# A modulated transformer block followed by two mixed-attention layers

A Trainium2 kernel in Tile, and a series of changes to it. Each change is traced through the code, then its result is given.

The kernel takes 256 tokens of width 2048 through a first block with adaptive modulation, indexer-selected attention and a gated feed-forward part, then through two layers whose heads are `fox`, `mla` and `diff`. Projections are a list of `Step` objects: a weight tile arrives under tag `raw`, `high` rounds it to F32R on ScalarE, `low` forms the remainder on VectorE, and TensorE multiplies both parts. Per-head work runs as Python generators on three lanes, each with PSUM tiles "a" and "b" and scratch tags of its own. `Side.spawn` counts the open jobs of a group, and `pick` starts a job only when every group named in its `after` stands at zero. Most large activations share SBUF tags with one slot each, so a tile's first write waits for the last readers of the earlier holder, and semaphores are generated from the recorded tile accesses.

## The inputs

The reference program's inputs, by name, type and shape:

~~~text
x: float32 [1, 256, 2048]
c: float32 [1, 2048]
positions: int32 [1, 256]
w_ada: float32 [1, 2048, 12288]
b_ada: float32 [1, 12288]
norm1_g: float32 [1, 2048]
w_in: float32 [1, 2048, 5456]
sb_norm_g: float32 [1, 1024]
dsa_norm_g: float32 [1, 1024]
w_out: float32 [1, 2048, 2048]
norm2_g: float32 [1, 2048]
w_up: float32 [1, 2048, 11008]
conv_w: float32 [1, 3, 11008]
conv_b: float32 [1, 11008]
w_down: float32 [1, 5504, 2048]
final_norm_g: float32 [2048]
norm_g_2: float32 [2, 2048]
w_in_2: float32 [2, 2048, 6726]
b_forget_2: float32 [2, 6]
mla_q_norm_g_2: float32 [2, 512]
w_uq_2: float32 [2, 512, 1152]
mla_kv_norm_g_2: float32 [2, 256]
w_ukv_2: float32 [2, 256, 1536]
lambda_q1_2: float32 [2, 64]
lambda_k1_2: float32 [2, 64]
lambda_q2_2: float32 [2, 64]
lambda_k2_2: float32 [2, 64]
diff_subln_g_2: float32 [2, 128]
rel_bias_2: float32 [32, 4]
w_out_2: float32 [2, 2048, 2048]
final_norm_g_2: float32 [2048]
~~~

## The kernel

This version passes the check below. Parts that the changes do not touch are left out, as marked.

~~~python
import math
from collections import deque
import numpy as np
import concourse.bass as bass
import concourse.tile as tile
from concourse import mybir
from concourse._compat import with_exitstack
F32 = mybir.dt.float32
F32R = mybir.dt.float32r
I32 = mybir.dt.int32
AF = mybir.ActivationFunctionType
ALU = mybir.AluOpType
AX = mybir.AxisListType
D = 2048
T = 256
P = 128
KD = D // P
D_FF = 5504
NFF = D_FF // P
FF_CHUNKS = ((0, 15), (15, 14), (29, 14))
TOPK = 64
NIN1 = 5456
EPS = 1e-6
NEG = -1e30
MARK = -3e38
BIG = 3e38
A_H, B_H, C_H = 6, 6, 4
IN_SIZES = (768, 768, 768, 6, 768, 512, 256, 64, 768, 512, 512, 512, 512)
IN_OFF = [0]
# ... lines 30 to 32 left out
COLUMNS = (
# ... lines 34 to 36 left out
TWO_PI = 2.0 * math.pi
LN_SET = "natural_log_exp_and_others"
CST = {}
LANES = 3
RAW, AHEAD, HIGH_AHEAD = 7, 4, 3
GAP = {"diff": 2, "sb": 1}
ADA_FIFO = 3
ADA_PARTS = (0, 1, 2, 4, 8, 12, 16)
ADA_ENGINES = "TTTPTTPPPTTTTT"
ADA_STEPS = ((0, 6, 8), (6, 17, 16), (17, 31, 16), (31, 46, 16), (46, 88, 60))
ADA_EXTRA = 11
ADA_FFN_STEPS = ((2, 26, 21), (80, 230, 32))
IN_PASSES = ((0, 8, 0, 1, ""), (0, 8, 1, 2, ""), (8, 22, 0, 2, ""), (0, 22, 2, 4, "put"), (0, 17, 4, 8, "put"),
             (0, 5, 8, 12, "put"), (17, 22, 4, 8, "put"), (5, 10, 8, 12, "put"), (0, 5, 12, 16, "put"), (5, 10, 12, 16, "put"), (10, 17, 8, 16, "put"), (17, 22, 8, 16, "put"))
IN_WIDE = 8
FF_TWICE = (0, 1, 3, 4, 7, 9, 10, 12, 13, 16, 18, 22, 24)
FF_PARTS = (0, 8, 16)
H2_TILES = (0, 4, 5, 8)
LEAD_IN, LEAD_FF = 4, 9
T5_AT = 180
def _t5_bucket(rel):
    n = np.abs(rel)
    base = np.where(rel > 0, 16, 0)
    edges = (8, 12, 16, 23, 32, 46, 64, 91)
    large = 7 + sum((n >= e).astype(np.int64) for e in edges)
    return base + np.where(n < 8, n, large)
def _constants():
    cols = []
    def put(name, a):
        full = np.zeros((P, a.shape[1]), np.float32)
        full[: a.shape[0]] = a
# ... lines 68 to 107 left out
class Lane:
    def __init__(self, psum, pool, n):
        self.psum, self.pool, self.n = psum, pool, n
    def ps(self, which, shape):
        return self.psum.tile(shape, F32, tag=f"l{self.n}{which}", name=f"l{self.n}{which}")
    def sb(self, tag, shape, dt=F32):
        return self.pool.tile(shape, dt, tag=f"l{self.n}_{tag}", name=f"l{self.n}_{tag}")
class Side:
    def __init__(self, lanes):
        self.lanes = lanes
        self.run = [None] * len(lanes)
# ... lines 119 to 124 left out
        self.open = {}
    def spawn(self, group, fn, after=()):
        self.open[group] = self.open.get(group, 0) + 1
        if group == "ada":
            self.wait.appendleft((group, fn, after))
        else:
            self.wait.append((group, fn, after))
    def pick(self, n):
        for j, (group, fn, after) in enumerate(self.wait):
            if self.tick >= self.next.get(group, 0) and not any(self.open.get(a, 0) for a in after):
                self.next[group] = self.tick + GAP.get(group, 0)
# ... lines 136 to 149 left out
    def advance(self):
        starts = 0
        self.tick += 1
        for n in range(len(self.lanes)):
            while self.run[n] is not None or (starts < 1 and n not in self.shut and self.pick(n)):
                starts += self.fresh
                self.fresh = 0
                if self.resume(n):
                    break
    def close(self, *lanes):
        self.shut = lanes
        while any(self.run[n] is not None for n in lanes):
# ... lines 162 to 174 left out
    def drain_all(self):
        while any(r is not None for r in self.run) or self.wait:
            self.advance()
            self.late()
class Step:
    __slots__ = ("parts", "mm", "post", "pre", "delay", "ada", "prep")
    def __init__(self, parts, mm, post=None, pre=None, delay=0, prep=None):
        self.parts, self.mm, self.post, self.pre, self.delay, self.ada, self.prep = parts, mm, post, pre, delay, 0, prep
# ... lines 183 to 190 left out
        def prep():
            for st in steps:
                if st.prep:
                    st.prep()
# ... lines 195 to 203 left out
def kernel_body(ctx, tc, I, out, plan):
    nc = tc.nc
    cst = I["constants"]
    PE, ACT, DVE = nc.tensor, nc.scalar, nc.vector
    cp = ctx.enter_context(tc.tile_pool(name="cp", bufs=1))
    sp = ctx.enter_context(tc.tile_pool(name="sp", bufs=1))
    wp = ctx.enter_context(tc.tile_pool(name="wp", bufs=1))
    lp = ctx.enter_context(tc.tile_pool(name="lp", bufs=1))
    dp = ctx.enter_context(tc.tile_pool(name="dp", bufs=1, space=bass.MemoryType.DRAM))
    pp = ctx.enter_context(tc.tile_pool(name="pp", bufs=1, space=bass.MemoryType.PSUM))
    ctx.enter_context(tc.manual_schedule())
    side = Side([Lane(pp, lp, n) for n in range(LANES)])
    XT = cp.tile([P, KD, T], F32, name="XT")
    def slot(tag, name):
        return sp.tile([P, 2, T], F32, tag=tag if isinstance(tag, str) else f"s{tag}", name=name)
    class Act:
        def __init__(self, letter, first=0, shift=0):
            self.letter, self.first, self.shift, self.t = letter, first, shift, {}
        def both(self, k):
            if k not in self.t:
                tag = f"{self.letter}{k // 2 - self.first + self.shift}{'hl'[k % 2]}"
                self.t[k] = sp.tile([P, 2, T], F32R, tag=tag, name=tag)
            return self.t[k]
        def H(self, k):
            return self.both(k)[:, 0, :]
        def L(self, k):
            return self.both(k)[:, 1, :]
    def b2(t, n=2):
        return t.unsqueeze(1).broadcast_to([t.shape[0], n, t.shape[1]])
    def ring(name, shape=(P, 2, T)):
        return lp.tile(list(shape), F32, tag="w", bufs=3, name=name)
    def const(name, tag=None, rows=P, eng=nc.gpsimd):
        o, n = CST[name]
        t = cp.tile([P, n], F32, tag=tag or f"c_{name}", name=f"c_{name}")
        eng.dma_start(t[:rows], cst[:rows, o : o + n])
        return t
    crow = [sp.tile([P, 1024], F32, tag="x0", name="crow"), cp.tile([P, 1024], F32, tag="k4", name="crow")]
    for h in range(2):
        ACT.dma_start(crow[h][:1], I["c"][:, 1024 * h : 1024 * (h + 1)])
    ccol = cp.tile([P, KD], F32, name="ccol")
    ACT.dma_start(ccol, I["columns"][:, :KD])
    ACT.preload_act_table_set("silu_and_others")
    ident = const("ident")
    freq = const("freq")
    ones = cp.tile([P, P], F32, name="ones")
    DVE.memset(ones, 1.0)
    kcol = cp.tile([P, 4], F32, name="kcol")
    DVE.memset(kcol[:, 0:1], 1.0)
    DVE.memset(kcol[:, 1:2], math.pi / 2)
    DVE.memset(kcol[:, 2:3], EPS)
    ONE, HALFPI, EPSC = kcol[:, 0:1], kcol[:, 1:2], kcol[:, 2:3]
    def split(dst, src, scale=None):
        h, l = dst
        ACT.activation(h, src, AF.Copy) if scale is None else ACT.activation(h, src, AF.Identity, scale=scale)
        if scale is None:
            DVE.tensor_tensor(l, src, h.bitcast(F32), ALU.subtract)
        else:
            DVE.scalar_tensor_tensor(l, src, scale, h.bitcast(F32), op0=ALU.mult, op1=ALU.subtract)
    def rsqrt(L, dst, ms, n, pre=None, w=T):
        er = L.sb("t1" if w == T else "rs1", [P, 2, w])
        e, r = er[:, 0], er[:, 1]
        if pre is not None:
            t = L.sb("t3", [P, w])
            DVE.tensor_tensor(t, ms, pre, ALU.mult)
            ms = t
        ACT.activation(r, ms, AF.Ln, scale=1.0 / n, bias=EPSC)
        DVE.tensor_scalar(e, ms, -0.5 / n, -0.5 * EPS, op0=ALU.mult, op1=ALU.add)
        ACT.activation(r, r, AF.Exp, scale=-0.5)
        DVE.tensor_tensor(e, e, r, ALU.mult)
        DVE.tensor_tensor(e, e, r, ALU.mult)
        DVE.scalar_tensor_tensor(dst, e, 1.5, r, op0=ALU.add, op1=ALU.mult)
    PC = cp.tile([P, sum(n for _, n in COLUMNS) - KD], F32, name="PC")
    nc.gpsimd.dma_start(PC, I["columns"][:, KD:])
    pcol = {name: sum(w for _, w in COLUMNS[1:j]) for j, (name, _) in enumerate(COLUMNS)}
    def col(name, j, n=1):
        o = pcol[name] + j
        return PC[:, o : o + n]
    for j in range(0, KD, 4):
        nc.sync.dma_start(XT[:, j : j + 4, :], I["x"][:, j : j + 4, :])
    posi = sp.tile([P, T], I32, tag="m3l", name="posi")
    nc.gpsimd.dma_start(posi, bass.AP(tensor=I["positions"].tensor, offset=I["positions"].offset, ap=[[0, P], [1, T]]))
    MOD = cp.tile([P, 96], F32, name="MOD")
    csil = cp.tile([P, KD], F32, name="csil")
    CROW = cp.tile([P, D], F32, name="CROW")
    SUMS = cp.tile([P, 2, 8, 2], F32, name="SUMS")
    crows = []
    def c_rows():
        for j in range(4):
            ps = side.lanes[j % 2].ps("ab"[j // 2], [P, 512])
            PE.matmul(ps, ones[:1], crow[j // 2][:1, 512 * (j % 2) : 512 * (j % 2 + 1)], start=True, stop=True)
            crows.append(ps)
# ... lines 295 to 298 left out
    taken = 0
    def fetch(dst, parts):
        nonlocal taken
        n = sum(kc * w for kc, w, _ in parts)
# ... lines 303 to 306 left out
    BLOCKS = [(f"k{k0}", k0 * P, D + k0 * P, (k1 - k0) * P) for k0, k1 in zip(ADA_PARTS, ADA_PARTS[1:])]
# ... lines 308 to 310 left out
    def ada_columns(b):
        return [(h, j) for j in range(b[3] // P) for h in range(2)]
# ... lines 313 to 343 left out
    def ada_on_pe(L, blk):
# ... lines 345 to 354 left out
        yield from ada_finish(L, blk, acc)
    def ada_eat(most=9):
        while most and ada_fifo and ada_fifo[0][3] + 1 <= ada["tick"]:
            most -= 1
            (blk, engine), k, raw, _ = ada_fifo[0]
            if engine == "P":
                if ada["busy"] is None and k == 0:
                    ada["busy"] = blk
                    side.spawn("ada", lambda L: ada_on_pe(L, blk))
                return
            ada_fifo.popleft()
            h, j, g = k
            DVE.tensor_tensor_reduce(raw, raw, CROW[:, 1024 * g : 1024 * (g + 1)], 1.0, 0.0, ALU.mult, ALU.add, SUMS[:, h, j, g : g + 1])
            nj = blk[3] // P
            if k == (1, nj - 1, 1):
                dst, bias = (ada_view(t, blk[1] // P, blk[2] // P, nj) for t in (MOD, col("b_ada", 0, 96)))
                DVE.tensor_tensor(dst, SUMS[:, :, :nj, 0], bias, ALU.add)
                DVE.tensor_tensor(dst, dst, SUMS[:, :, :nj, 1], ALU.add)
                ada_done.add(blk[0])
    def ada_raw():
        ada["taken"] += 1
        if ada["taken"] > 4:
            return wp.tile([P, 1024], F32, tag="raw", bufs=RAW, name="ada")
        tag, n = ("wl", 3) if ada["taken"] < 4 else ("wh", HIGH_AHEAD + 1)
        return wp.tile([P, 1024], F32, tag=tag, bufs=n, name="ada")
# ... lines 380 to 392 left out
    def ada_tick(n):
# ... lines 394 to 396 left out
        ada_fetch(n)
    def ada_until(*blocks):
        while any(b not in ada_done for b in blocks):
            due = any(p[0][0] in blocks for p in ada_plan)
            ada_tick(2 if due and ada["credit"] <= 0 else 0)
            side.late()
    def mod(part, m):
        return MOD[:, part * 16 + m : part * 16 + m + 1]
    steps = []
    def mm_feature(ps, act, ks, n, first, last):
        blocks = [(m, min(P, n - m * P)) for m in range((n + P - 1) // P)]
        def go(wh, wl):
# ... lines 409 to 416 left out
        return go
    def mm_halves(ps, act, ks, first, last):
        def go(wh, wl):
            order = [(j, m) for m in range(2) for j in range(len(ks))] if last else [(j, m) for j in range(len(ks)) for m in range(2)]
# ... lines 421 to 425 left out
        return go
    def mm_token(ps, act, ks, n, first, last):
        def go(wh, wl):
            for j, k in enumerate(ks):
# ... lines 430 to 436 left out
    def unit(loads, n, ks, act, evac, token=False, pre=None, kc=4, koff=0, pre_at=0, delay=0, halves=None):
        ps = [None]
        pieces = [ks[i : i + kc] for i in range(0, len(ks), kc)]
        for i, pk in enumerate(pieces):
# ... lines 441 to 448 left out
            def mm(wh, wl, first=first, core=core):
                if first and halves:
                    ps[0] = [pp.tile([P, 2, T], F32, tag=tag, bufs=2 if tag == "mm" else 1, name=tag) for tag in halves]
                elif first:
                    ps[0] = pp.tile([P, 2, T], F32, tag="mm", bufs=2, name="mm")
                core(wh, wl)
            steps.append(Step(parts, mm, (lambda: evac(ps[0])) if last else None, pre if i == pre_at else None, delay))
    def mat(name, c0, n, row=0):
        return [(0, n, name, row, c0)]
    G = {}
    HALF = (Act("m", 0, 4), Act("a", 0, 0))
    MIX, H2 = Act("m"), Act("a")
    free = deque()
    def mix_pair(i):
        for k in (2 * i, 2 * i + 1):
            if k not in MIX.t:
                MIX.t[k] = sp.tile([P, 2, T], F32R, tag=free.popleft(), name=f"mix{k}")
    RS1 = cp.tile([P, T], F32, tag="RSa", name="RS1")
    a1 = cp.tile([P, KD], F32, name="a1")
    acc = cp.tile([P, 2, T], F32, tag="sq1", name="sqacc")
    def start_x():
        ps = side.lanes[-1].ps("b", [P, T])
        ada["tick"] += 1
        for j in range(4):
            x = [XT[:, 4 * j + 2 * h : 4 * j + 2 * h + 2, :] for h in range(2)]
            sq, more = ring("sq"), slot(f"a{5 + j % 2}h", "more")
            ACT.activation(sq, x[0], AF.Square)
            c_silu(j)
            DVE.tensor_tensor(more, x[1], x[1], ALU.mult)
            DVE.tensor_tensor(sq, sq, more, ALU.add)
            for m in range(2):
                PE.matmul(ps, ones, sq[:, m], start=j == 0 and m == 0, stop=j == 3 and m == 1)
        return ps
    def keep_busy(L, which, n, rhs=None):
        ps = L.ps(which, [P, T])
        for _ in range(n):
            PE.matmul(ps, ones, XT[:, 0, :] if rhs is None else rhs, start=True, stop=True)
# ... lines 486 to 491 left out
    def rope_tables():
# ... lines 493 to 515 left out
        yield
    def h_tile(act, k, RS, a, sh, pool=False):
        t = ring("ht", (P, T))
        if pool:
            nc.gpsimd.tensor_tensor(t, XT[:, k, :], RS, ALU.mult)
            nc.gpsimd.tensor_scalar(t, t, a[:, k : k + 1], None, op0=ALU.mult)
        else:
            DVE.scalar_tensor_tensor(t, XT[:, k, :], a[:, k : k + 1], RS, op0=ALU.mult, op1=ALU.mult)
        b = mod(sh, k)
        ACT.activation(act.H(k), t, AF.Identity, bias=b)
        DVE.scalar_tensor_tensor(act.L(k), t, b, act.H(k).bitcast(F32), op0=ALU.add, op1=ALU.subtract)
    def acol(dst, lo, n, part, gname):
        DVE.scalar_tensor_tensor(dst[:, lo : lo + n], MOD[:, part * 16 + lo : part * 16 + lo + n], 1.0, col(gname, lo, n), op0=ALU.add, op1=ALU.mult)
    perm1 = cp.tile([P, 2 * P], F32, tag="k3", name="perm1")
    causal = cp.tile([P, T], F32, name="causal")
    sbk = cp.tile([P, 512], F32, tag="k2", name="sbk")
    NTRI, STNEG, NONE_ = (sbk[:, j * P : (j + 1) * P] for j in range(3))
    DUPI, DUPX = (perm1[:, j * P : (j + 1) * P] for j in range(2))
    SDS = [(j + 16) % 32 for j in range(32)]
    SIX = [(j + 8) % 16 if j < 16 else j for j in range(32)]
    COSD, COSI, SIND, SINI = COS1[:, 0, :], COS1[:, 1, :], SIN1[:, 0, :], SIN1[:, 1, :]
    xn = slot("a4h", "xn")
    def late_consts():
        DVE.memset(NONE_, -1.0)
        for t, nm in ((perm1, "perm1"), (causal, "causal"), (NTRI, "ntri"), (STNEG, "stneg")):
            o, n = CST[nm]
            ACT.dma_start(t, cst[:, o : o + n])
            yield
    def first_tile(k):
        x = xn[:, k, :]
        v = ring("hv", (P, T))
        a, b = a1[:, k : k + 1], mod(0, k)
        ACT.activation(HALF[0].H(k), x, AF.Identity, bias=b, scale=a)
        DVE.tensor_scalar(v, x, a, b, op0=ALU.mult, op1=ALU.add)
        DVE.tensor_tensor(HALF[0].L(k), v, HALF[0].H(k).bitcast(F32), ALU.subtract)
# ... lines 551 to 554 left out
    S = {}
    W_IN = ("w_in", 0)
    def rope_tile(L, s, perm, R, cos, sin, nt=2):
# ... lines 558 to 561 left out
        else:
# ... lines 563 to 565 left out
            yield True
        DVE.tensor_tensor(t[:R, :nt], src, b2(sin[:R], nt), ALU.mult)
        DVE.tensor_tensor(s[:R, :nt], s[:R, :nt], b2(cos[:R], nt), ALU.mult)
        DVE.tensor_tensor(s[:R, :nt], s[:R, :nt], t[:R, :nt], ALU.add)
        yield
    def rope_dup(L, dst, s, dup, pdup, cos, sin):
        ps = L.ps("a", [P, 2, T])
        PE.matmul(ps[:, 0, :], dup[:64], s[:64, :], start=True, stop=True)
        PE.matmul(ps[:, 1, :], pdup[:64], s[:64, :], start=True, stop=True)
        yield True
        t = L.sb("t1", [P, 2, T])
        DVE.tensor_tensor(t[:, 0], ps[:, 0, :], cos, ALU.mult)
        DVE.tensor_tensor(t[:, 1], ps[:, 1, :], sin, ALU.mult)
        DVE.tensor_tensor(dst, t[:, 0], t[:, 1], ALU.add)
        yield
    kix = cp.tile([P, T], F32, tag="kdup", name="kix")
    wix = cp.tile([P, 2, 16], F32, name="wix")
    vds = cp.tile([P, 2, P], F32, tag="vds", name="vds")
    selm = cp.tile([P, 3, P], F32, tag="selm", name="selm")
    def small1(L):
        s = S["small"]
        yield from rope_dup(L, kix, s[:, 0, :], DUPI, DUPX, COSI, SINI)
        ps = L.ps("b", [P, 2, 16])
        for tt in range(2):
            PE.transpose(ps[:, tt, :], s[64:80, 0, tt * P : (tt + 1) * P], ident[64:80, 64:80])
        yield True
        DVE.tensor_scalar(wix, ps, 2.0**-5, None, op0=ALU.mult)
        yield
    def vds_tok(L):
        ps = L.ps("b", [P, 2, P])
        for tt in range(2):
            PE.transpose(ps[:, tt, :], S["kvds"][:, 1, tt * P : (tt + 1) * P], ident)
        yield True
        ACT.copy(vds, ps)
        yield
    def indexer(L, qt):
        n = P * (qt + 1)
        sc = L.sb("t3", [P, 384])[:, :n]
        tsl = slice(qt * P, (qt + 1) * P)
        for g in range(4):
            ps = [L.ps("ab"[j], [P, 2, T]) for j in range(2)]
            for m in range(2):
                for j in range(2):
                    po = 64 * j
                    PE.matmul(ps[j][:, m, :n], S[f"qix{g}"][po : po + 64, m, tsl], kix[po : po + 64, :n], start=True, stop=True)
            yield True
            for j in range(2):
                r = L.sb("t1", [P, 2, T])
                ACT.activation(r[:, :, :n], ps[j][:, :, :n], AF.Relu)
                for m in range(2):
                    hd = 4 * g + 2 * m + j
                    w = wix[:, qt, hd : hd + 1]
                    if hd == 0:
                        DVE.tensor_scalar(sc, r[:, m, :n], w, None, op0=ALU.mult)
                    else:
                        DVE.scalar_tensor_tensor(sc, r[:, m, :n], w, sc, op0=ALU.mult, op1=ALU.add)
            yield
        msk = causal[:, T - n :]
        DVE.tensor_tensor(sc, sc, msk, ALU.add)
        m8 = L.sb("m8", [P, 8])
        for r in range(TOPK // 8):
            DVE.max(m8, sc)
            DVE.match_replace(sc, m8, sc, MARK)
            if r % 2:
                yield
        o = selm[:, 0, :] if qt == 0 else selm[:, 1:3, :].rearrange("p a b -> p (a b)")
        DVE.tensor_scalar(o, sc, -2e38, NEG, op0=ALU.is_gt, op1=ALU.mult)
        DVE.tensor_tensor(o, o, msk, ALU.min)
        yield
    QS = ((0, P), (P, 3 * P))
    def softmax(L, z, Pt, masks, scale, tag=""):
        mx = L.sb("mx" + tag, [P, 2])
        sm = L.sb("sm" + tag, [P, 2])
        for qt, (a, b) in enumerate(QS):
            DVE.tensor_tensor_reduce(Pt[:, a:b], z[:, a:b], masks[qt], -scale, BIG, ALU.add, ALU.min, mx[:, qt : qt + 1])
        for qt, (a, b) in enumerate(QS):
            ACT.activation(Pt[:, a:b], Pt[:, a:b], AF.Exp, bias=mx[:, qt : qt + 1], scale=-1.0, accum_out=sm[:, qt : qt + 1])
        rc = L.sb("rc" + tag, [P, 2])
        DVE.reciprocal(rc, sm)
        return rc
    def scores(z, pairs):
        for qt, (a, b) in enumerate(QS):
            for x, (q, k) in enumerate(pairs):
                PE.matmul(z[:, a:b], q[:, qt * P : (qt + 1) * P], k[:, : b - a], start=x == 0, stop=x == len(pairs) - 1)
    def pv(L, Pt, v):
        pt = L.ps("a", [P, 3, P])
        for j in range(3):
            PE.transpose(pt[:, j, :], Pt[:, j * P : (j + 1) * P], ident)
        yield True
        PT = L.sb("t2", [P, 3, P])
        ACT.copy(PT, pt)
        yield
        o = L.ps("b", [P, T])
        PE.matmul(o[:, 0:P], v(0), PT[:, 0, :], start=True, stop=True)
        PE.matmul(o[:, P:T], v(0), PT[:, 1, :], start=True, stop=False)
        PE.matmul(o[:, P:T], v(1), PT[:, 2, :], start=False, stop=True)
        yield True
        return o
    def merge(L, o, idx, g, acc, first):
        mix_pair(idx // 2)
        ACT.activation(MIX.H(idx), o, AF.Identity, scale=g)
        DVE.scalar_tensor_tensor(MIX.L(idx), o, g, MIX.H(idx).bitcast(F32), op0=ALU.mult, op1=ALU.subtract)
        sq = L.sb("t1", [P, 2, T])
        ACT.activation(sq[:, 0], o, AF.Square)
        if first:
            DVE.tensor_copy(acc, sq[:, 0])
        else:
            DVE.tensor_tensor(acc, acc, sq[:, 0], ALU.add)
    sqo = cp.tile([P, 2, T], F32, tag="sqq", name="sqo")
    sqd, sqs = sqo[:, 0], sqo[:, 1]
    RSd = cp.tile([P, T], F32, tag="RSb", name="RSd")
    RSs = cp.tile([P, T], F32, tag="RSc", name="RSs")
    done = {"d": 0, "s": 0}
    def rs_o(L, acc, dst):
        ps = L.ps("b", [P, T])
        PE.matmul(ps, ones, acc, start=True, stop=True)
        yield True
        rsqrt(L, dst, ps, 1024)
        yield
    def dsa_head(L, h):
        z = L.ps("a", [P, 384])
        s = S[f"qds{h // 2}"]
        scores(z, [(s[:, h % 2, :], S["kvds"][:, 0, :])])
        yield True
        Pt = L.sb("t3", [P, 384])
        sel = selm.rearrange("p a b -> p (a b)")
        rc = softmax(L, z, Pt, (sel[:, 0:P], sel[:, P:]), P**-0.5)
        for qt, (a, b) in enumerate(QS):
            DVE.tensor_scalar(Pt[:, a:b], Pt[:, a:b], rc[:, qt : qt + 1], None, op0=ALU.mult)
        yield
        yield
        o = yield from pv(L, Pt, lambda tt: vds[:, tt, :])
        if done["d"] == 0:
            free.extend([f"m{j}{x}" for j in range(4) for x in "hl"])
        merge(L, o, 8 + h, col("dsa_norm_g", h), sqd, done["d"] == 0)
        done["d"] += 1
        done[h] = 1
        if done.get(h ^ 1):
            free.append(f"s{1 + h // 2}")
# ... lines 705 to 738 left out
    def in_evac(name, i, first, last, how, scale=None, then=None):
        R = 80 if name == "small" else P
# ... lines 741 to 753 left out
    def rope_now(name, perm, R, cos, sin, nt=2):
        def go():
            s, t = S[name][:R, :nt], ring("rot")[:R, :nt]
            DVE.stream_shuffle(t, s, perm)
            DVE.tensor_tensor(t, t, b2(sin[:R], nt), ALU.mult)
            DVE.tensor_tensor(s, s, b2(cos[:R], nt), ALU.mult)
            DVE.tensor_tensor(s, s, t, ALU.add)
        return go
    def h_part(L, lo, n):
        acol(a1, lo, n, 1, "norm1_g")
        yield
        for k in range(lo, lo + n):
            h_tile(HALF[k // 8], k, RS1, a1, 0)
            yield
    def after_qix():
        for qt in (1, 0):
            side.spawn("idx", lambda L, qt=qt: indexer(L, qt), after=("rix",))
    def after_qds():
        for h in range(8):
            side.spawn("dsa", lambda L, h=h: dsa_head(L, h), after=("rds", "idx"))
        side.spawn("rsd", lambda L: rs_o(L, sqd, RSd), after=("dsa",))
    def kvds_job():
        rope_now("kvds", SDS, 32, COSD, SIND, nt=1)()
        side.spawn("rds", vds_tok)
    def both(*fs):
        def go():
            for f in fs:
                f()
        return go
    class Whole:
        both = staticmethod(lambda k: HALF[k // 8].both(k))
        H = staticmethod(lambda k: HALF[k // 8].H(k))
        L = staticmethod(lambda k: HALF[k // 8].L(k))
    units = []
    def u(*args, **kw):
        units.append((args, kw))
# ... lines 790 to 807 left out
    BANK_ALL = [("mm", 2), ("mm", 2)] + [(f"l{n}{x}", 1) for n in range(LANES) for x in "ab"]
    open_at = []
    def in_unit(n, k0, k1, how, bank, held, kc=4):
# ... lines 811 to 813 left out
        R = min(w, P)
# ... lines 815 to 819 left out
        def prep():
            ps[0] = pp.tile([P, 2, T], F32, tag=bank[0], bufs=bank[1], name=bank[0])
            if how == "put":
                ACT.copy(ps[0][:R], S[name][:R] if nt == 2 else b2(S[name][:R, 0, :]))
# ... lines 824 to 829 left out
                def extra(wh, k=ks[0]):
                    PE.matmul(ps[0][:R, 1, :], wh[:, 0, :R], Whole.H(k), start=False, stop=True, skip_group_check=True)
# ... lines 832 to 871 left out
    a2 = cp.tile([P, KD], F32, name="a2")
    def add_sq(acc, src, u, scale=None):
        sq = ring("sq")
        if scale is None:
            ACT.activation(sq, src, AF.Square)
        else:
            for j in range(2):
                ACT.activation(sq[:, j], src[:, j], AF.Square, scale=scale[j])
        if u == 0:
            nc.gpsimd.tensor_copy(acc, sq)
        else:
            nc.gpsimd.tensor_tensor(acc, acc, sq, ALU.add)
    def wout_evac(u, RS, last):
        def ev(ps):
# ... lines 886 to 888 left out
            if late:
                sq = side.lanes[8 - u].sb("t1", [P, 2, T])
                G["lastsq"] = G.get("lastsq", []) + [sq]
            for j in range(2):
                DVE.scalar_tensor_tensor(t[:, j], ps[:, j, :], mod(2, 2 * u + j), RS, op0=ALU.mult, op1=ALU.mult)
                if late:
                    DVE.tensor_tensor(x[:, j], x[:, j], t[:, j], ALU.add)
                    ACT.activation(sq[:, j], x[:, j], AF.Square)
            if not late:
                DVE.tensor_tensor(x, x, t, ALU.add)
                if last:
                    add_sq(sq1, x, u)
                if last and u == 5:
                    ada_until(*norm2_blocks(*FF_PARTS[:2]))
                    acol(a2, 0, FF_PARTS[1], 4, "norm2_g")
                    G["xa"] = [slot(f"m{6 + j // 2}{'hl'[j % 2]}", "xa") for j in range(4)]
                    for k in range(FF_PARTS[1]):
                        ACT.activation(G["xa"][k // 2][:, k % 2], XT[:, k, :], AF.Copy, scale=a2[:, k : k + 1])
        return ev
    def norm2_blocks(k0, k1):
        return [f"n{k}" for k in range(k0, k1, 4)]
    def norm2():
        flush()
        side.close(1)
        L = side.lanes[0]
        RS2 = G["RS2"] = cp.tile([P, T], F32, tag="RSa", name="RS2")
        ps = L.ps("b", [P, T])
        for x, q in enumerate([sq1[:, 0], sq1[:, 1]] + [sq[:, j] for sq in G["lastsq"] for j in range(2)]):
            PE.matmul(ps, ones, q, start=x == 0, stop=x == 5)
        keep_busy(L, "a", 5)
        rsqrt(L, RS2, ps, D)
        keep_busy(L, "a", 1, RS2)
        h2_tiles(*H2_TILES[:2])
    def h2_tiles(lo, hi):
        for k in range(lo, hi):
            t = ring("ht", (P, T))
            (nc.gpsimd if k % 2 else DVE).tensor_tensor(t, G["xa"][k // 2][:, k % 2], G["RS2"], ALU.mult)
            ACT.activation(H2.H(k), t, AF.Identity, bias=mod(3, k))
            DVE.scalar_tensor_tensor(H2.L(k), t, mod(3, k), H2.H(k).bitcast(F32), op0=ALU.add, op1=ALU.subtract)
    def wout_start(groups, half):
        if half:
            ada_until("b4", "b5")
        side.drain(*groups)
    def h2_rest(L, k0, k1):
        acol(a2, k0, k1 - k0, 4, "norm2_g")
        yield
        for k in range(k0, k1):
            h_tile(H2, k, G["RS2"], a2, 3, pool=k % 2 == 1)
            yield
    W_OUT = ("w_out", 0)
# ... lines 939 to 945 left out
    W_UP, W_DOWN = ("w_up", 0), ("w_down", 0)
    partial = {}
    BANKS = (("mm", "mm"), ("l1a", "l1b"))
    banks = iter(n % 2 for n in range(1000))
    def fold(dst, ps, more=False):
        for m in range(2):
            a = dst[:, m, :]
# ... lines 953 to 993 left out
    fgn = cp.tile([P, KD], F32, name="fgn")
    sq2 = cp.tile([P, 2, T], F32, tag="sq2", name="sq2")
# ... lines 996 to 1014 left out
    def up_unit(pair, k0, k1, evac, pre=None):
        unit([(0, P, W_UP, 0, pair * P), (P, P, W_UP, 0, D_FF + pair * P)], 256,
             list(range(k0, k1)), H2, evac, pre=pre, halves=BANKS[next(banks)])
# ... lines 1018 to 1031 left out
    def opened():
        side.shut = ()
    XA = [Act("a"), Act("a")]
    for c, (f0, nf) in enumerate(FF_CHUNKS):
        GV = Act("m")
# ... lines 1037 to 1049 left out
    rsx = cp.tile([P, 2], F32, name="rsx")
    rsk = cp.tile([P, 2], F32, name="rsk")
    def block2_consts():
        rp = cp.tile([P, 2 * T], F32, tag="k2", name="rope2")
        nc.gpsimd.dma_start(rp, cst[:, CST["rope2"][0] : CST["rope2"][0] + 2 * T])
        G["cosb"], G["sinb"] = rp[:, :T], rp[:, T:]
        pm = cp.tile([P, 4 * P], F32, tag="k3", name="perm2")
# ... lines 1057 to 1059 left out
        oh = sp.tile([P, 384], F32, tag="s8", name="oh")
        nc.gpsimd.dma_start(oh[:32], cst[:32, CST["onehot"][0] : CST["onehot"][0] + 384])
        rb = cp.tile([P, 4], F32, name="rb")
        nc.gpsimd.dma_start(rb[:32], I["rel_bias_2"])
        bf = cp.tile([P, 2], F32, name="bf")
        nc.gpsimd.dma_start(bf[64:70], I["b_forget_2"].rearrange("l h -> h l"))
        G["bf"] = bf
        lam = sp.tile([P, 8, 64], F32, tag="s9", name="lamin")
# ... lines 1068 to 1071 left out
    def t5_job(L):
# ... lines 1073 to 1075 left out
        d = cp.tile([P, 2, 2], F32, name="lamd")
# ... lines 1077 to 1080 left out
        G["lamd"] = d
        yield
        dt = dp.tile([4, P, 384], F32, name="t5d")
        ps = L.ps("a", [P, 384])
        PE.matmul(ps[:4], G["rb"][:32, :], G["oh"][:32], start=True, stop=True)
        yield True
        f = L.sb("t2", [P, 384])
        DVE.tensor_copy(f[:4], ps[:4])
        dr = dp.tile([4, 384], F32, name="t5r")
        nc.gpsimd.dma_start(dr, f[:4])
        for _ in range(3):
            yield
        nc.gpsimd.dma_start(dt, bass.AP(tensor=dr.tensor, offset=dr.offset, ap=[[384, 4], [0, P], [1, 384]]))
        for _ in range(3):
            yield
        t5 = cp.tile([P, 4, T], F32, tag="k4", name="t5")
        for h in range(4):
            nc.gpsimd.dma_start(t5[:, h, :], bass.AP(tensor=dt.tensor, offset=dt.offset + h * P * 384 + 127, ap=[[383, P], [1, T]]))
        for _ in range(4):
            yield
        DVE.tensor_tensor(t5, t5, b2(G["chunk"], 4), ALU.add)
        G["t5"] = t5
        yield
    def rs_cols(L, RS, dst, hold=0):
        for _ in range(hold):
            yield
        ps = L.ps("b", [P, 2, P])
        for tt in range(2):
            PE.transpose(ps[:, tt, :], RS[:, tt * P : (tt + 1) * P], ident)
        yield True
        DVE.tensor_copy(dst, ps[:, :, 0])
        yield
    def first_rs(L):
# ... lines 1114 to 1117 left out
        r1 = cp.tile([P, T], F32, tag="RSb", name="r1")
# ... lines 1119 to 1122 left out
        r2 = cp.tile([P, T], F32, tag="RSc", name="r2")
        RSX = G["rsx"] = cp.tile([P, T], F32, tag="RSa", name="RSX")
# ... lines 1125 to 1129 left out
    def second_x(L, r1):
# ... lines 1131 to 1134 left out
        e = cp.tile([P, 2, 2], F32, name="lame")
        ACT.activation(e, G["lamd"], AF.Exp)
        nl = cp.tile([P, 2], F32, name="lamv")
        gl = cp.tile([P, 2], F32, name="gl")
# ... lines 1139 to 1144 left out
    def layer_rs(L):
# ... lines 1146 to 1148 left out
        RSX = G["rsx"]
# ... lines 1150 to 1152 left out
    def layer(l):
        S2 = {}
        W = ("w_in_2", l)
        WO = ("w_out_2", l)
        WUQ = ("w_uq_2", l)
        WUKV = ("w_ukv_2", l)
        last = l == 1
        kd = list(range(KD))
        def need_rs():
            side.drain("rsx")
        def fm_evac(name, i, RS, scale=None, then=None, nt=2, R=P, need=False):
            def ev(ps):
                if need:
# ... lines 1166 to 1175 left out
        def tm_evac(name, i, rcol, then=None):
            def ev(ps):
                side.drain("rsc")
                s = S2[name] = slot(i, name)
                for tt in range(2):
                    ACT.activation(s[:, tt], ps[:, tt, :], AF.Copy, scale=rcol[:, tt : tt + 1])
                if then:
                    then(s)
            return ev
        RSX = lambda: G["rsx"]
        def small2(s):
            S2["krd"] = cp.tile([P, T], F32, tag="kdup", name="krd")
            S2["cq"] = cp.tile([P, 2, 6], F32, tag="cq", name="cq")
            ncum = S2["ncum"] = cp.tile([P, T], F32, tag="vds", name="ncum")
            cq = S2["cq"]
            def kr(L):
                yield from rope_dup(L, S2["krd"], s[:, 0, :], G["dupi"], G["dupb"], G["cosb"], G["sinb"])
            def af(L):
                r = slice(64, 70)
                x = L.sb("t1", [P, T])
                e = L.sb("t3", [P, T])
                c = L.sb("t2", [P, T])
                DVE.tensor_scalar(x[r], s[r, 0, :], G["bf"][r, l : l + 1], None, op0=ALU.add)
                ACT.activation(e[r], x[r], AF.Abs)
                ACT.activation(e[r], e[r], AF.Exp, scale=-1.0)
                ACT.activation(e[r], e[r], AF.Ln, bias=ONE[r])
                DVE.scalar_tensor_tensor(e[r], x[r], 0.0, e[r], op0=ALU.min, op1=ALU.subtract)
                DVE.memset(x[r], 1.0)
                DVE.tensor_tensor_scan(c[r], x[r], e[r], 0.0, ALU.mult, ALU.add)
                DVE.tensor_scalar(ncum[r], c[r], -1.0, None, op0=ALU.mult)
                S2["nd"] = dp.tile([6, T], F32, name=f"nd{l}")
                nc.gpsimd.dma_start(S2["nd"], ncum[r])
                yield
                ps = L.ps("b", [P, 2, 8])
                for tt in range(2):
                    PE.transpose(ps[:, tt, :6], c[r, tt * P : (tt + 1) * P], ident[r, r])
                yield True
                DVE.tensor_copy(cq, ps[:, :, :6])
                yield
            side.spawn("sm2", kr)
            side.spawn("sm2", af)
        def normalise(Pt, rc):
            for qt, (a, b) in enumerate(QS):
                DVE.tensor_scalar(Pt[:, a:b], Pt[:, a:b], rc[:, qt : qt + 1], None, op0=ALU.mult)
        def fox(L, h):
            q, k = S2[f"aq{h // 2}"], S2[f"ak{h // 2}"][:, h % 2, :]
            v = S2[f"av{h // 2}"]
            M = L.sb("t2", [P, 384])
            nd = S2["nd"]
            nc.gpsimd.dma_start(M[:, P:], bass.AP(tensor=nd.tensor, offset=nd.offset + h * T, ap=[[0, P], [1, T]]))
            yield
            z = L.ps("a", [P, 384])
            scores(z, [(q[:, h % 2, :], k)])
            yield True
            cq = S2["cq"]
            DVE.scalar_tensor_tensor(M[:, :P], M[:, P : 2 * P], cq[:, 0, h : h + 1], causal[:, P:], op0=ALU.add, op1=ALU.add)
            DVE.scalar_tensor_tensor(M[:, P:], M[:, P:], cq[:, 1, h : h + 1], causal, op0=ALU.add, op1=ALU.add)
            Pt = L.sb("t3", [P, 384])
            rc = softmax(L, z, Pt, (M[:, :P], M[:, P:]), 1.0)
            normalise(Pt, rc)
            yield
            yield
            o = yield from pv(L, Pt, lambda tt: v[:, tt, (h % 2) * P : (h % 2 + 1) * P])
            ACT.copy(q[:, h % 2, :], o)
        def mla(L, h):
            qn, kn = S2[f"qn{h // 2}"], S2[f"kn{h // 2}"][:, h % 2, :]
            v = S2[f"bv{h // 2}"]
            po = slice(64 * (h % 2), 64 * (h % 2) + 64)
            qr = S2[f"qr{h // 4}"][po, (h // 2) % 2, :]
            z = L.ps("a", [P, 384])
            scores(z, [(qn[:, h % 2, :], kn), (qr, S2["krd"][po])])
            yield True
            Pt = L.sb("t3", [P, 384])
            ch = G["chunk"]
            rc = softmax(L, z, Pt, (ch[:, P:], ch), 192.0**-0.5)
            normalise(Pt, rc)
            yield
            yield
            o = yield from pv(L, Pt, lambda tt: v[:, tt, (h % 2) * P : (h % 2 + 1) * P])
            ACT.copy(qn[:, h % 2, :], o)
        def diff(L, h):
            q, k = S2[f"dq{h // 2}"], S2[f"dk{h // 2}"]
            v = S2[f"dv{h // 2}"]
            zs = []
            for j in range(2):
                z = L.ps("ab"[j], [P, 384])
                po = slice(64 * j, 64 * j + 64)
                scores(z, [(q[po, h % 2, :], k[po, h % 2, :])])
                zs.append(z)
            yield True
            t5 = G["t5"][:, h, :]
            P1 = L.sb("t3", [P, 384])
            P2 = L.sb("t2", [P, 384])
            r1 = softmax(L, zs[0], P1, (t5[:, P:], t5), 1.0)
            yield
# ... lines 1271 to 1289 left out
        H, CQ, M = XA[l], Act("m", 0, 5), Act("m")
        R = {}
# ... lines 1292 to 1299 left out
            def then_a(s, j=j):
                for h in (2 * j, 2 * j + 1):
                    side.spawn("fox", lambda L, h=h: fox(L, h), after=("sm2",))
# ... lines 1303 to 1308 left out
            def then_c(s, j=j):
                for h in (2 * j, 2 * j + 1):
                    side.spawn("diff", lambda L, h=h: diff(L, h), after=("x2",))
# ... lines 1312 to 1335 left out
        def lora_start():
            side.drain("x2")
            side.open["kv"] = 1
            R["rs", 2] = cp.tile([P, T], F32, tag="RSb", name="RSQ")
            R["rs", 1] = cp.tile([P, T], F32, tag="RSc", name="RSK")
            R["acc", 2] = cp.tile([P, 2, T], F32, tag="sqq", name="sqq")
            R["acc", 1] = cp.tile([P, 2, T], F32, tag="sq2", name="sqk")
            R["x0"] = sp.tile([P, 4, T], F32, tag="x0", name="cq")
# ... lines 1344 to 1348 left out
        GATES = [(O_AG, "aq", 0, j) for j in range(3)] + [(O_BG, "qn", 6, j) for j in range(3)] + [(O_DG, "dq", 12, j) for j in range(2)]
        WHERE = (11, lambda: R["x1"][:, 0:2, :], lambda: R["x1"][:, 2:4, :], 10, 8, 9, 11, 10)
        def gate(i):
# ... lines 1352 to 1363 left out
            def pre():
                if i == 1:
                    side.drain("lora")
                    R["x1"] = sp.tile([P, 4, T], F32, tag="x0", name="gates")
# ... lines 1368 to 1373 left out
        def wait_lora():
            flush()
            side.drain("lora")
        def rs_of(nu):
            return lambda: R["rs", nu]
        for j in range(3):
            unit([(0, P, WUQ, 0, 384 * j), (P, P, WUQ, 0, 384 * j + 192)], 256, list(range(2, 6)), CQ,
                 fm_evac(f"qn{j}", 5 + j, rs_of(2)), pre=wait_lora if j == 0 else None, koff=2)
        def rope_b(name, nt=2):
            return lambda s: side.spawn("rb", lambda L: rope_tile(L, S2[name], G["pb"], P, G["cosb"], G["sinb"], nt=nt))
# ... lines 1384 to 1399 left out
        def wait_gates():
            flush()
            side.drain("gate")
# ... lines 1403 to 1413 left out
        else:
            fin = {}
            def fin_evac(u):
# ... lines 1417 to 1428 left out
                return ev
            pres = {0: wait_gates, 7: lambda: ACT.preload_act_table_set(LN_SET)}
            for u_ in range(8):
                unit(mat(WO, 256 * u_, 256), 256, kd, M, fin_evac(u_), pre=pres.get(u_))
            def finish():
                L = side.lanes[0]
# ... lines 1435 to 1446 left out
    ada_before = [b[0] for b in BLOCKS if b[0][0] == "k"] + ["b4", "b5"] + norm2_blocks(*FF_PARTS[:2])
    def spread(lo, hi, count):
        for x in range(count):
            steps[lo + x * (hi - lo) // count].ada += 1
# ... lines 1451 to 1470 left out
    N = len(steps)
    def prep(j):
        if j < N and steps[j].prep:
            steps[j].prep()
    def load(j):
        if 0 <= j < N:
            st = steps[j]
            w = wp.tile([P, 4 * T], F32, tag="raw", bufs=RAW, name="raw")
            fetch(w, st.parts)
            bufs[j] = w
    def high(j):
        if 0 <= j < N:
            st = steps[j]
            w = bufs[j]
            wh = wp.tile([P, 4, T], F32R, tag="wh", bufs=HIGH_AHEAD + 1, name="wh")
            for a, h in st.views(w, wh):
                ACT.activation(h, a, AF.Copy)
            bufs[j] = (w, wh)
    def low(j):
        if 0 <= j < N:
            st = steps[j]
            w, wh = bufs[j]
            wl = wp.tile([P, 4, T], F32R, tag="wl", bufs=3, name="wl")
            for (a, h), (_, l) in zip(st.views(w, wh), st.views(w, wl)):
                DVE.tensor_tensor(l, a, h.bitcast(F32), ALU.subtract)
            bufs[j] = (wh, wl)
# ... lines 1497 to 1504 left out
    c_rows()
    ms = start_x()
    ACT.preload_act_table_set(LN_SET)
    keep_busy(side.lanes[-1], "a", 4)
    ada_eat(3)
    rsqrt(side.lanes[-1], RS1, ms, D)
    keep_busy(side.lanes[-1], "a", 4, RS1)
    ada_eat(1)
    acol(a1, 0, 1, 1, "norm1_g")
    high(0)
    DVE.tensor_tensor(xn[:, 0], XT[:, 0, :], RS1, ALU.mult)
    first_tile(0)
    low(0)
    DVE.tensor_tensor(xn[:, 1], XT[:, 1, :], RS1, ALU.mult)
    prep(0)
    for j in range(1, HIGH_AHEAD):
        high(j)
    low(1)
    second_tile()
# ... lines 1524 to 1560 left out
WEIGHTS = ("w_ada", "w_in", "w_out", "w_up", "w_down", "w_in_2", "w_uq_2", "w_ukv_2", "w_out_2")
AS_THEY_ARE = ("c", "positions", "b_forget_2", "lambda_q1_2", "lambda_k1_2", "lambda_q2_2", "lambda_k2_2", "rel_bias_2")
def layout(inputs):
# ... lines 1564 to 1570 left out
    return a
def lay_weights(dst, inputs, plan):
    full = {n: np.asarray(inputs[n]) for n in WEIGHTS}
    end = 0
# ... lines 1575 to 1587 left out
def kernel(**inputs):
# ... lines 1589 to 1592 left out
    for name, a in layout(inputs).items():
        arrays[f"in_{name}_dram"] = a
        aps[name] = nc.dram_tensor(f"in_{name}_dram", a.shape, mybir.dt.from_np(a.dtype), kind="ExternalInput").ap()
    out = nc.dram_tensor("out_0_dram", (P, KD, T), F32, kind="ExternalOutput").ap()
# ... lines 1597 to 1603 left out
~~~

## The check

Each version is built for the chip and then run in the instruction-level simulator with its race detector on. The run must end, and the outputs must be finite and agree with the reference within bounds. A version can fail by a data race (a PSUM bank conflict among them), a semaphore race, a deadlock, NaN or inf, wrong values, a read of memory that it has not written, or a refusal by the build. The simulator fills memory that was never written with NaN and refuses most reads of bytes that still belong to an earlier tile. Tile gives a tile its slot at its first write; tiles of one tag take their slots in the order in which the code first writes them, while other ready work may be reordered; a deadlock over slots is found when the kernel is built.

## Change 1, to the kernel above

~~~diff
--- before.py
+++ after.py
@@ -1203,8 +1203,6 @@
                 DVE.memset(x[r], 1.0)
                 DVE.tensor_tensor_scan(c[r], x[r], e[r], 0.0, ALU.mult, ALU.add)
                 DVE.tensor_scalar(ncum[r], c[r], -1.0, None, op0=ALU.mult)
-                S2["nd"] = dp.tile([6, T], F32, name=f"nd{l}")
-                nc.gpsimd.dma_start(S2["nd"], ncum[r])
                 yield
                 ps = L.ps("b", [P, 2, 8])
                 for tt in range(2):
@@ -1220,16 +1218,15 @@
         def fox(L, h):
             q, k = S2[f"aq{h // 2}"], S2[f"ak{h // 2}"][:, h % 2, :]
             v = S2[f"av{h // 2}"]
-            M = L.sb("t2", [P, 384])
-            nd = S2["nd"]
-            nc.gpsimd.dma_start(M[:, P:], bass.AP(tensor=nd.tensor, offset=nd.offset + h * T, ap=[[0, P], [1, T]]))
-            yield
             z = L.ps("a", [P, 384])
+            n = L.ps("b", [P, T])
+            PE.matmul(n, ident[64:70, 64 + h : 65 + h].broadcast_to([6, P]), S2["ncum"][64:70], start=True, stop=True)
             scores(z, [(q[:, h % 2, :], k)])
             yield True
+            M = L.sb("t2", [P, 384])
             cq = S2["cq"]
-            DVE.scalar_tensor_tensor(M[:, :P], M[:, P : 2 * P], cq[:, 0, h : h + 1], causal[:, P:], op0=ALU.add, op1=ALU.add)
-            DVE.scalar_tensor_tensor(M[:, P:], M[:, P:], cq[:, 1, h : h + 1], causal, op0=ALU.add, op1=ALU.add)
+            DVE.scalar_tensor_tensor(M[:, :P], n[:, :P], cq[:, 0, h : h + 1], causal[:, P:], op0=ALU.add, op1=ALU.add)
+            DVE.scalar_tensor_tensor(M[:, P:], n, cq[:, 1, h : h + 1], causal, op0=ALU.add, op1=ALU.add)
             Pt = L.sb("t3", [P, 384])
             rc = softmax(L, z, Pt, (M[:, :P], M[:, P:]), 1.0)
             normalise(Pt, rc)
~~~

In `fox`, the DRAM round trip through `S2["nd"]` is replaced by a matmul that spreads one row of `S2["ncum"]` over all partitions into the PSUM tile `n`. Two things are to be checked: whether the broadcast column of `ident` selects exactly row `64 + h` of an `ncum` already written, and whether both reads of `n` precede `pv`'s write of the same lane's "b" tile.

`ident[64:70, 64 + h : 65 + h]` is one column of the identity over six partitions: 1 in row 64 + h, 0 in the other five. `broadcast_to([6, P])` repeats it over 128 stationary columns, and `S2["ncum"][64:70]` is the moving operand on the same partitions. A matmul computes `lhsT.T @ rhs` (the Trainium skill, "TensorE: Matmul & The Clock Gate"), so `n[p, t]` is `ncum[64 + h, t]` for every p. `af` writes all of `ncum[r]`, with `r = slice(64, 70)`, as a job of group "sm2". `fox` is spawned with `after=("sm2",)`, the same gate under which the earlier version read `S2["nd"]`, which `af` made after the same write of `ncum`, so the row is selected exactly and is written first.

`n` has 256 fp32 columns, 1024 bytes, inside one bank of the lane's "b" tag. Its readers are the two `scalar_tensor_tensor` calls, each with `n` as its only PSUM input. They fill the 128 + 256 columns of `M` before `softmax` reads it. `pv` asks for `o = L.ps("b", [P, T])` after that, and the tag has one slot, so the first write of `o` waits for both reads.

Verdict: it passes the check.

Result: the version passed the check.

## Change 2, on top of change 1

~~~diff
--- before.py
+++ after.py
@@ -41,13 +41,13 @@
 RAW, AHEAD, HIGH_AHEAD = 7, 4, 3
 GAP = {"diff": 2, "sb": 1}
 ADA_FIFO = 3
-ADA_PARTS = (0, 1, 2, 4, 8, 12, 16)
-ADA_ENGINES = "TTTPTTPPPTTTTT"
-ADA_STEPS = ((0, 6, 8), (6, 17, 16), (17, 31, 16), (31, 46, 16), (46, 88, 60))
+ADA_PARTS = (0, 1, 2, 4, 6, 8, 12, 16)
+ADA_ENGINES = "TTTTTTTPPPTTTTT"
+ADA_STEPS = ((0, 5, 8), (5, 11, 8), (11, 20, 8), (20, 30, 16), (30, 44, 16), (44, 92, 60))
 ADA_EXTRA = 11
 ADA_FFN_STEPS = ((2, 26, 21), (80, 230, 32))
-IN_PASSES = ((0, 8, 0, 1, ""), (0, 8, 1, 2, ""), (8, 22, 0, 2, ""), (0, 22, 2, 4, "put"), (0, 17, 4, 8, "put"),
-             (0, 5, 8, 12, "put"), (17, 22, 4, 8, "put"), (5, 10, 8, 12, "put"), (0, 5, 12, 16, "put"), (5, 10, 12, 16, "put"), (10, 17, 8, 16, "put"), (17, 22, 8, 16, "put"))
+IN_PASSES = ((0, 8, 0, 1, ""), (0, 8, 1, 2, ""), (8, 22, 0, 2, ""), (0, 22, 2, 4, "add"), (0, 8, 4, 6, "put"), (0, 8, 6, 8, "put"), (8, 17, 4, 8, "put"), (17, 22, 4, 8, "put"),
+             (0, 5, 8, 12, "put"), (5, 10, 8, 12, "put"), (0, 5, 12, 16, "put"), (5, 10, 12, 16, "put"), (10, 17, 8, 16, "put"), (17, 22, 8, 16, "put"))
 IN_WIDE = 8
 FF_TWICE = (0, 1, 3, 4, 7, 9, 10, 12, 13, 16, 18, 22, 24)
 FF_PARTS = (0, 8, 16)
@@ -242,7 +242,6 @@
         ACT.dma_start(crow[h][:1], I["c"][:, 1024 * h : 1024 * (h + 1)])
     ccol = cp.tile([P, KD], F32, name="ccol")
     ACT.dma_start(ccol, I["columns"][:, :KD])
-    ACT.preload_act_table_set("silu_and_others")
     ident = const("ident")
     freq = const("freq")
     ones = cp.tile([P, P], F32, name="ones")
@@ -765,12 +764,14 @@
         for k in range(lo, lo + n):
             h_tile(HALF[k // 8], k, RS1, a1, 0)
             yield
+    side.open["qix"] = 1
     def after_qix():
+        side.open["qix"] = 0
         for qt in (1, 0):
             side.spawn("idx", lambda L, qt=qt: indexer(L, qt), after=("rix",))
     def after_qds():
         for h in range(8):
-            side.spawn("dsa", lambda L, h=h: dsa_head(L, h), after=("rds", "idx"))
+            side.spawn("dsa", lambda L, h=h: dsa_head(L, h), after=("rds", "qix", "idx"))
         side.spawn("rsd", lambda L: rs_o(L, sqd, RSd), after=("dsa",))
     def kvds_job():
         rope_now("kvds", SDS, 32, COSD, SIND, nt=1)()
@@ -903,7 +904,7 @@
                     acol(a2, 0, FF_PARTS[1], 4, "norm2_g")
                     G["xa"] = [slot(f"m{6 + j // 2}{'hl'[j % 2]}", "xa") for j in range(4)]
                     for k in range(FF_PARTS[1]):
-                        ACT.activation(G["xa"][k // 2][:, k % 2], XT[:, k, :], AF.Copy, scale=a2[:, k : k + 1])
+                        nc.gpsimd.tensor_scalar(G["xa"][k // 2][:, k % 2], XT[:, k, :], a2[:, k : k + 1], None, op0=ALU.mult)
         return ev
     def norm2_blocks(k0, k1):
         return [f"n{k}" for k in range(k0, k1, 4)]
@@ -920,11 +921,18 @@
         keep_busy(L, "a", 1, RS2)
         h2_tiles(*H2_TILES[:2])
     def h2_tiles(lo, hi):
-        for k in range(lo, hi):
-            t = ring("ht", (P, T))
-            (nc.gpsimd if k % 2 else DVE).tensor_tensor(t, G["xa"][k // 2][:, k % 2], G["RS2"], ALU.mult)
-            ACT.activation(H2.H(k), t, AF.Identity, bias=mod(3, k))
-            DVE.scalar_tensor_tensor(H2.L(k), t, mod(3, k), H2.H(k).bitcast(F32), op0=ALU.add, op1=ALU.subtract)
+        for k0 in range(lo, hi, 2):
+            xa, rs = G["xa"][k0 // 2], G["RS2"]
+            if k0 == 0:
+                for j in range(2):
+                    DVE.tensor_tensor(xa[:, j], xa[:, j], rs, ALU.mult)
+                    ACT.activation(H2.H(j), xa[:, j], AF.Identity, bias=mod(3, j))
+            else:
+                DVE.tensor_tensor(xa, xa, b2(rs), ALU.mult)
+                for j in range(2):
+                    ACT.activation(H2.H(k0 + j), xa[:, j], AF.Identity, bias=mod(3, k0 + j))
+            for j in range(2):
+                DVE.scalar_tensor_tensor(H2.L(k0 + j), xa[:, j], mod(3, k0 + j), H2.H(k0 + j).bitcast(F32), op0=ALU.add, op1=ALU.subtract)
     def wout_start(groups, half):
         if half:
             ada_until("b4", "b5")
~~~

The change re-cuts the `ADA_PARTS` and `IN_PASSES` schedules, turns one "put" pass into "add", gates `dsa` on "qix", moves the `xa` scaling to GpSimd, and makes `h2_tiles` work in place on pairs. Two things are to be checked: whether the "add" pass adds each partial sum into `S` exactly once, and whether every span from `H2_TILES` matches the pairs held in `xa`.

The printed `prep` of `in_unit` copies `S[name]` into the bank only under `how == "put"`, so the entry `(0, 22, 2, 4, "add")` opens its banks without the earlier sum. In the new `IN_PASSES`, units 0 to 7 meet k-tiles 0, 1, 2–3, 4–5 and 6–7, and units 8 to 21 meet 0–1, 2–3 and 4–7. All of them then meet 8 to 15. No unit meets a k-tile twice, and the "add" entry covers each unit once. What decides is not here.

`H2_TILES` stays `(0, 4, 5, 8)`, and `xa` pair i holds tiles 2i and 2i + 1. `norm2` uses span (0, 4); the bounds 4, 5, 8 leave (4, 5) and (5, 8). Span (4, 5) runs `k0 = 4`, scales pair 2 by `RS2` and writes tiles 4 and 5. Span (5, 8) runs `k0 = 5`, and 5 // 2 is pair 2 again: it is scaled a second time, and tile 4's data goes to `H2` tile 5, tile 5's to tile 6. At `k0 = 7`, tile 6's data goes to tile 7 and tile 7's to tile 8. The feed-forward matmuls multiply wrong features.

Verdict: it gives wrong values.

Result: the version gave wrong values.

~~~text
output 0 (1, 256, 2048): relative error 1.372e+00 (under 2e-2 is asked for); farthest at (0, 205, 259): -36.290958404541016 for 23.410070419311523
~~~

## Change 3, on top of change 1

~~~diff
--- before.py
+++ after.py
@@ -47,11 +47,11 @@
 ADA_EXTRA = 11
 ADA_FFN_STEPS = ((2, 26, 21), (80, 230, 32))
 IN_PASSES = ((0, 8, 0, 1, ""), (0, 8, 1, 2, ""), (8, 22, 0, 2, ""), (0, 22, 2, 4, "put"), (0, 17, 4, 8, "put"),
-             (0, 5, 8, 12, "put"), (17, 22, 4, 8, "put"), (5, 10, 8, 12, "put"), (0, 5, 12, 16, "put"), (5, 10, 12, 16, "put"), (10, 17, 8, 16, "put"), (17, 22, 8, 16, "put"))
+             (0, 5, 8, 12, "put"), (17, 22, 4, 8, "put"), (5, 10, 8, 12, "put"), (5, 10, 12, 16, "put"), (0, 5, 12, 16, "put"), (10, 17, 8, 16, "put"), (17, 22, 8, 16, "put"))
 IN_WIDE = 8
 FF_TWICE = (0, 1, 3, 4, 7, 9, 10, 12, 13, 16, 18, 22, 24)
 FF_PARTS = (0, 8, 16)
-H2_TILES = (0, 4, 5, 8)
+H2_TILES = (0, 4, 6, 8)
 LEAD_IN, LEAD_FF = 4, 9
 T5_AT = 180
 def _t5_bucket(rel):
@@ -765,12 +765,14 @@
         for k in range(lo, lo + n):
             h_tile(HALF[k // 8], k, RS1, a1, 0)
             yield
+    side.open["qix"] = 1
     def after_qix():
+        side.open["qix"] = 0
         for qt in (1, 0):
             side.spawn("idx", lambda L, qt=qt: indexer(L, qt), after=("rix",))
     def after_qds():
         for h in range(8):
-            side.spawn("dsa", lambda L, h=h: dsa_head(L, h), after=("rds", "idx"))
+            side.spawn("dsa", lambda L, h=h: dsa_head(L, h), after=("rds", "qix", "idx"))
         side.spawn("rsd", lambda L: rs_o(L, sqd, RSd), after=("dsa",))
     def kvds_job():
         rope_now("kvds", SDS, 32, COSD, SIND, nt=1)()
@@ -903,7 +905,7 @@
                     acol(a2, 0, FF_PARTS[1], 4, "norm2_g")
                     G["xa"] = [slot(f"m{6 + j // 2}{'hl'[j % 2]}", "xa") for j in range(4)]
                     for k in range(FF_PARTS[1]):
-                        ACT.activation(G["xa"][k // 2][:, k % 2], XT[:, k, :], AF.Copy, scale=a2[:, k : k + 1])
+                        nc.gpsimd.tensor_scalar(G["xa"][k // 2][:, k % 2], XT[:, k, :], a2[:, k : k + 1], None, op0=ALU.mult)
         return ev
     def norm2_blocks(k0, k1):
         return [f"n{k}" for k in range(k0, k1, 4)]
@@ -920,11 +922,18 @@
         keep_busy(L, "a", 1, RS2)
         h2_tiles(*H2_TILES[:2])
     def h2_tiles(lo, hi):
-        for k in range(lo, hi):
-            t = ring("ht", (P, T))
-            (nc.gpsimd if k % 2 else DVE).tensor_tensor(t, G["xa"][k // 2][:, k % 2], G["RS2"], ALU.mult)
-            ACT.activation(H2.H(k), t, AF.Identity, bias=mod(3, k))
-            DVE.scalar_tensor_tensor(H2.L(k), t, mod(3, k), H2.H(k).bitcast(F32), op0=ALU.add, op1=ALU.subtract)
+        for k0 in range(lo, hi, 2):
+            xa, rs = G["xa"][k0 // 2], G["RS2"]
+            if k0 == 0:
+                for j in range(2):
+                    DVE.tensor_tensor(xa[:, j], xa[:, j], rs, ALU.mult)
+                    ACT.activation(H2.H(j), xa[:, j], AF.Identity, bias=mod(3, j))
+            else:
+                DVE.tensor_tensor(xa, xa, b2(rs), ALU.mult)
+                for j in range(2):
+                    ACT.activation(H2.H(k0 + j), xa[:, j], AF.Identity, bias=mod(3, k0 + j))
+            for j in range(2):
+                DVE.scalar_tensor_tensor(H2.L(k0 + j), xa[:, j], mod(3, k0 + j), H2.H(k0 + j).bitcast(F32), op0=ALU.add, op1=ALU.subtract)
     def wout_start(groups, half):
         if half:
             ada_until("b4", "b5")
@@ -1081,23 +1090,19 @@
         G["lamd"] = d
         yield
         dt = dp.tile([4, P, 384], F32, name="t5d")
-        ps = L.ps("a", [P, 384])
-        PE.matmul(ps[:4], G["rb"][:32, :], G["oh"][:32], start=True, stop=True)
-        yield True
-        f = L.sb("t2", [P, 384])
-        DVE.tensor_copy(f[:4], ps[:4])
-        dr = dp.tile([4, 384], F32, name="t5r")
-        nc.gpsimd.dma_start(dr, f[:4])
-        for _ in range(3):
-            yield
-        nc.gpsimd.dma_start(dt, bass.AP(tensor=dr.tensor, offset=dr.offset, ap=[[384, 4], [0, P], [1, 384]]))
-        for _ in range(3):
+        for h in range(4):
+            ps = L.ps("a", [P, 384])
+            PE.matmul(ps, G["rb"][:32, h : h + 1].broadcast_to([32, P]), G["oh"][:32], start=True, stop=True)
+            yield True
+            f = L.sb("t2", [P, 384])
+            DVE.tensor_copy(f, ps)
+            nc.gpsimd.dma_start(dt[h], f)
             yield
         t5 = cp.tile([P, 4, T], F32, tag="k4", name="t5")
         for h in range(4):
             nc.gpsimd.dma_start(t5[:, h, :], bass.AP(tensor=dt.tensor, offset=dt.offset + h * P * 384 + 127, ap=[[383, P], [1, T]]))
-        for _ in range(4):
-            yield
+        yield
+        yield
         DVE.tensor_tensor(t5, t5, b2(G["chunk"], 4), ALU.add)
         G["t5"] = t5
         yield
@@ -1502,17 +1507,15 @@
     c_rows()
     ms = start_x()
     ACT.preload_act_table_set(LN_SET)
-    keep_busy(side.lanes[-1], "a", 4)
-    ada_eat(3)
     rsqrt(side.lanes[-1], RS1, ms, D)
-    keep_busy(side.lanes[-1], "a", 4, RS1)
-    ada_eat(1)
+    ada_until("k0")
     acol(a1, 0, 1, 1, "norm1_g")
-    high(0)
-    DVE.tensor_tensor(xn[:, 0], XT[:, 0, :], RS1, ALU.mult)
-    first_tile(0)
+    for m in range(2):
+        DVE.tensor_tensor(xn[:, m], XT[:, m, :], RS1, ALU.mult)
+        if m == 0:
+            first_tile(0)
+            high(0)
     low(0)
-    DVE.tensor_tensor(xn[:, 1], XT[:, 1, :], RS1, ALU.mult)
     prep(0)
     for j in range(1, HIGH_AHEAD):
         high(j)
~~~

The change reorders two input passes, gates `dsa` on "qix", pairs tiles in `h2_tiles`, builds `t5d` one head at a time, and starts up through `ada_until("k0")`. Two things are to be checked: whether `ada_until("k0")` can finish without a slot that only later code releases, and whether each `dt[h]` holds its head's row on all partitions before the `t5` loads read it.

`ADA_PARTS` begins 0, 1, so block "k0" has one column tile in each of two halves and two row halves `g`: four pieces, the last being `(1, 0, 1)`, which adds "k0" to `ada_done`. `ada_raw` gives the first three tiles tag "wl" with 3 slots and the fourth tag "wh" with 4, so none waits for a release. The version it starts from ate 3 + 1 pieces here and then read `MOD`, so all four are already in `ada_fifo`. `high(0)` and `low(0)` are written after their reduces, and these four pieces need no later release.

For each head, `rb[:32, h : h + 1]` broadcast to 128 columns puts the same 384-column row on all partitions of `ps`; `f` copies it whole and `dt[h]` receives it. Tags "a" and "t2" have one slot, so the next head waits for the copy and for the DMA's read. The `t5` load reads row p at columns 127 − p to 382 − p, inside 384, and waits for the recorded writes of `dt` to complete. The bounds (0, 4, 6, 8) are all even, so each `xa` pair is scaled once. The count of "qix" stands at 1 until `after_qix` sets it to 0 and, in the same call, spawns both `indexer` jobs under "idx", so no `dsa` head starts before `selm` is written, whichever reordered pass ends first.

Verdict: it passes the check.

Result: the version passed the check.

## Change 4, on top of change 1

~~~diff
--- before.py
+++ after.py
@@ -47,7 +47,7 @@
 ADA_EXTRA = 11
 ADA_FFN_STEPS = ((2, 26, 21), (80, 230, 32))
 IN_PASSES = ((0, 8, 0, 1, ""), (0, 8, 1, 2, ""), (8, 22, 0, 2, ""), (0, 22, 2, 4, "put"), (0, 17, 4, 8, "put"),
-             (0, 5, 8, 12, "put"), (17, 22, 4, 8, "put"), (5, 10, 8, 12, "put"), (0, 5, 12, 16, "put"), (5, 10, 12, 16, "put"), (10, 17, 8, 16, "put"), (17, 22, 8, 16, "put"))
+             (0, 5, 8, 12, "put"), (17, 22, 4, 8, "put"), (5, 10, 8, 12, "put"), (5, 10, 12, 16, "put"), (0, 5, 12, 16, "put"), (10, 17, 8, 16, "put"), (17, 22, 8, 16, "put"))
 IN_WIDE = 8
 FF_TWICE = (0, 1, 3, 4, 7, 9, 10, 12, 13, 16, 18, 22, 24)
 FF_PARTS = (0, 8, 16)
@@ -765,12 +765,14 @@
         for k in range(lo, lo + n):
             h_tile(HALF[k // 8], k, RS1, a1, 0)
             yield
+    side.open["qix"] = 1
     def after_qix():
+        side.open["qix"] = 0
         for qt in (1, 0):
             side.spawn("idx", lambda L, qt=qt: indexer(L, qt), after=("rix",))
     def after_qds():
         for h in range(8):
-            side.spawn("dsa", lambda L, h=h: dsa_head(L, h), after=("rds", "idx"))
+            side.spawn("dsa", lambda L, h=h: dsa_head(L, h), after=("rds", "qix", "idx"))
         side.spawn("rsd", lambda L: rs_o(L, sqd, RSd), after=("dsa",))
     def kvds_job():
         rope_now("kvds", SDS, 32, COSD, SIND, nt=1)()
@@ -903,7 +905,7 @@
                     acol(a2, 0, FF_PARTS[1], 4, "norm2_g")
                     G["xa"] = [slot(f"m{6 + j // 2}{'hl'[j % 2]}", "xa") for j in range(4)]
                     for k in range(FF_PARTS[1]):
-                        ACT.activation(G["xa"][k // 2][:, k % 2], XT[:, k, :], AF.Copy, scale=a2[:, k : k + 1])
+                        nc.gpsimd.tensor_scalar(G["xa"][k // 2][:, k % 2], XT[:, k, :], a2[:, k : k + 1], None, op0=ALU.mult)
         return ev
     def norm2_blocks(k0, k1):
         return [f"n{k}" for k in range(k0, k1, 4)]
@@ -920,11 +922,18 @@
         keep_busy(L, "a", 1, RS2)
         h2_tiles(*H2_TILES[:2])
     def h2_tiles(lo, hi):
-        for k in range(lo, hi):
-            t = ring("ht", (P, T))
-            (nc.gpsimd if k % 2 else DVE).tensor_tensor(t, G["xa"][k // 2][:, k % 2], G["RS2"], ALU.mult)
-            ACT.activation(H2.H(k), t, AF.Identity, bias=mod(3, k))
-            DVE.scalar_tensor_tensor(H2.L(k), t, mod(3, k), H2.H(k).bitcast(F32), op0=ALU.add, op1=ALU.subtract)
+        for k0 in range(lo, hi, 2):
+            xa, rs = G["xa"][k0 // 2], G["RS2"]
+            if k0 == 0:
+                for j in range(2):
+                    DVE.tensor_tensor(xa[:, j], xa[:, j], rs, ALU.mult)
+                    ACT.activation(H2.H(j), xa[:, j], AF.Identity, bias=mod(3, j))
+            else:
+                DVE.tensor_tensor(xa, xa, b2(rs), ALU.mult)
+                for j in range(2):
+                    ACT.activation(H2.H(k0 + j), xa[:, j], AF.Identity, bias=mod(3, k0 + j))
+            for j in range(2):
+                DVE.scalar_tensor_tensor(H2.L(k0 + j), xa[:, j], mod(3, k0 + j), H2.H(k0 + j).bitcast(F32), op0=ALU.add, op1=ALU.subtract)
     def wout_start(groups, half):
         if half:
             ada_until("b4", "b5")
~~~

The change swaps two entries of `IN_PASSES`, makes `dsa` wait for "qix" too, moves the `xa` scaling to GpSimd, and has `h2_tiles` multiply `xa` in place two tiles at a time. Two things are to be checked: whether `dsa_head` reads `selm` only after both `indexer` jobs, and whether the spans of `H2_TILES` make `h2_tiles` scale each `xa` pair by `RS2` exactly once.

`side.open["qix"] = 1` is set above the definition of `after_qds`, which queues the heads, and `dsa_head` is spawned with `after=("rds", "qix", "idx")`. `after_qix` sets "qix" to 0 and, in the same call, spawns two `indexer` jobs, each of which raises the "idx" count. `pick` refuses a job while any named group is above zero. No head can start between the two counts, so `selm` is written by both indexers before it is read, whichever of the two swapped passes ends first.

`G["xa"]` has four tiles, and tile i holds k = 2i and 2i + 1. The new loop steps `range(lo, hi, 2)` and picks `G["xa"][k0 // 2]`, which suits only an even `k0`. `H2_TILES` is `(0, 4, 5, 8)`: after (0, 4) come (4, 5) and (5, 8). The first of these multiplies `xa[2]` by `RS2` at `k0 = 4`. The second starts at `k0 = 5`, where 5 // 2 = 2, and multiplies `xa[2]` again. `H2.H(5)` and `H2.H(6)` then take tiles 4 and 5 with `RS2` squared, and `k0 = 7` puts tiles 6 and 7 into `H2` places 7 and 8. The matmuls on `H2` use misplaced inputs.

Verdict: it gives wrong values.

Result: the version gave wrong values.

~~~text
output 0 (1, 256, 2048): relative error 1.372e+00 (under 2e-2 is asked for); farthest at (0, 205, 259): -36.29095458984375 for 23.410070419311523
~~~
